# A change to a kernel

A Trainium2 kernel in raw Bass. Each change is traced through the code before it is run; then its result is given, and at the end why.

## The inputs

From the reference program:

~~~python
D_MODEL = 1024
BATCH = 1
SEQ = 512
DEPTH = 2
DEC_BATCH = 8
DEC_SEQ = 1
PAST_LEN = 2048
PAGE_SIZE = 128
N_META = 16
N_MIXERS = 2
N_ATTN_LAYERS = (DEPTH + 1) // 2
N_SSD_LAYERS = DEPTH // 2
N_HEADS = 16
HEAD_DIM = D_MODEL // N_HEADS
N_KV_HEADS = 4
N_IDX_HEADS = 8
IDX_DIM = 64
TOPK_MAX = 256
Q_BLOCK = 128
Q_DIM = N_HEADS * HEAD_DIM
KV_DIM = N_KV_HEADS * HEAD_DIM
QI_DIM = N_IDX_HEADS * IDX_DIM
ATTN_IN_DIM = Q_DIM + 2 * KV_DIM + QI_DIM + IDX_DIM + N_IDX_HEADS
D_INNER = 2 * D_MODEL
SSD_HEAD_DIM = 64
SSD_HEADS = D_INNER // SSD_HEAD_DIM
SSD_GROUPS = 4
HEADS_PER_GROUP = SSD_HEADS // SSD_GROUPS
D_STATE = 128
CONV_W = 4
CONV_DIM = D_INNER + 2 * SSD_GROUPS * D_STATE
SSD_IN_DIM = D_INNER + CONV_DIM + SSD_HEADS
CHUNK = 128
FFN_HIDDEN = 2816
EPS = 1e-6
kernel_name = 'dsa_ssd_macaron_meta_hybrid_step'
~~~

The reference program's inputs, by name, type and shape:

~~~text
x_prompt: float32 [1, 512, 1024]
x_sample: float32 [8, 1, 1024]
cache_k: float32 [1, 161, 128, 4, 64]
cache_v: float32 [1, 161, 128, 4, 64]
cache_kidx: float32 [1, 161, 128, 64]
page_table: int32 [8, 16]
state_ssm: float32 [1, 8, 32, 64, 128]
state_conv: float32 [1, 8, 3, 3072]
meta_tokens: float32 [16, 1024]
norm_ffn_a: float32 [2, 1024]
w_ffn_a_in: float32 [2, 1024, 5632]
w_ffn_a_out: float32 [2, 2816, 1024]
norm_mix: float32 [2, 1024]
norm_ffn_b: float32 [2, 1024]
w_ffn_b_in: float32 [2, 1024, 5632]
w_ffn_b_out: float32 [2, 2816, 1024]
w_attn_in: float32 [1, 1024, 2120]
q_norm: float32 [1, 64]
k_norm: float32 [1, 64]
kidx_norm: float32 [1, 64]
w_attn_out: float32 [1, 1024, 1024]
w_ssd_in: float32 [1, 1024, 5152]
conv_w: float32 [1, 4, 3072]
conv_b: float32 [1, 3072]
dt_bias: float32 [1, 32]
a_log: float32 [1, 32]
d_skip: float32 [1, 32]
gate_norm: float32 [1, 2048]
w_ssd_out: float32 [1, 2048, 1024]
~~~

## The kernel

This version passes the check below. Parts that the changes do not touch are left out, as marked.

~~~python
from contextlib import ExitStack
import numpy as np
import concourse.bass as bass
from concourse import mybir
F32 = mybir.dt.float32
F32R = mybir.dt.float32r
BF16 = mybir.dt.bfloat16
I32 = mybir.dt.int32
U32 = mybir.dt.uint32
ALU = mybir.AluOpType
ACT = mybir.ActivationFunctionType
AX = mybir.AxisListType
# ... lines 13 to 16 left out
META, SEQ, S = 16, 512, 8
# ... lines 18 to 39 left out
BIG = 1e30
GONE = -3e38
# ... lines 42 to 46 left out
def _section(name, count):
    SECTIONS.append((name, sum(c for _, _, c in SECTIONS), count))
# ... lines 49 to 60 left out
BASE = {name: base for name, base, _ in SECTIONS}
COUNT = {name: count for name, _, count in SECTIONS}
# ... lines 63 to 65 left out
class Chain:
# ... lines 67 to 76 left out
    def after(self, n):
        self.eng.wait_ge(self.sem, n)
# ... lines 79 to 85 left out
def build(nc, I, O, upto=99):
# ... lines 87 to 116 left out
    dve_chain, pool_chain, act_chain = sem("dve_chain"), sem("pool_chain"), sem("act_chain")
# ... lines 118 to 126 left out
    bias = sb("bias", [P, 4, T], F32, core_ctx)
# ... lines 128 to 214 left out
    def chunks(eng, count, body, chain=None, per=0):
# ... lines 216 to 231 left out
        def load(i, u, wait=True):
# ... lines 233 to 370 left out
    def dve_normed_out(dve, chain, section, dst, k, count, first=0, tiles=2):
# ... lines 372 to 399 left out
    def pool_sumsq(pool, chain, k, section, tiles=1):
# ... lines 401 to 450 left out
        base = BASE[section] + first
        lo = META if section == "ssd_in" and first == 13 else kept_from(section)
        def body(i, u, norm=None):
            n, slot = base + u, (base + u) % 2
            pe.wait_ge(epilogue_done, i + (n + 1))
            pe.wait_ge(wl_ready, i + (n + 1))
            for kt in range(DT):
                if norm is not None and kt == (NORM_AT if norm else NORM_AT + 1):
                    pe_norm(pe, norm)
                ready(kt)
                for t in range(tiles):
                    c = (kt * 2 + t) * P
                    for w, x in ((wh, xh), (wh, xl), (wl, xh)):
                        for h in range(2):
                            mm = nc.tensor.matmul(acc[:, slot * 4 + 2 * t + h, 0:(N - lo) // 2], w[:, slot, c:c + P],
                                                  x[:, kt, half_of(lo, h)],
                                                  start=(kt == 0 and w is wh and x is xh),
                                                  stop=(kt == DT - 1 and w is wl))
            mm.then_inc(chunk_done, 1)
        count = COUNT[section] if count is None else count
        if norm is None:
            chunks(pe, count, body)
            return
        body(0, 0, norm)
        pe.wait_ge(std_ready, norm + 1)
        body(0, 1)
        with pe.Fori(1, count // 2) as i:
            for u in range(2):
                body(i * 2, u)
    def pe_singles(pe, section, kts, rh, rl, ready):
        base, lo = BASE[section], kept_from(section)
        def body(i, u):
            n, slot = base + u, (base + u) % 2
            pe.wait_ge(epilogue_done, i + (n + 1))
            pe.wait_ge(wl_ready, i + (n + 1))
            for kt in range(kts):
                ready(kt)
                for w, xlow in ((wh, False), (wh, True), (wl, False)):
                    for h in range(2):
                        x = (rl if xlow else rh)(kt)[:, half_of(lo, h)]
                        mm = nc.tensor.matmul(acc[:, slot * 4 + h, 0:(N - lo) // 2], w[:, slot, kt * P:(kt + 1) * P], x,
                                              start=(kt == 0 and w is wh and not xlow),
                                              stop=(kt == kts - 1 and w is wl))
            mm.then_inc(chunk_done, 1)
        chunks(pe, COUNT[section], body)
    def pe_ffn(pe, f, k):
        for g, kts in enumerate(GROUPS):
            pe_pairs(pe, f"in{f}{g}", lambda kt: pe.wait_ge(xl_ready, DT * k + kt + 1), norm=None if g else k)
            pe_singles(pe, f"out{f}{g}", kts, lambda kt: gh[:, kt], lambda kt: gl[:, kt],
                       lambda kt: pe.wait_ge(g_ready, GBASE[f, g] + kt + 1 + CREDIT))
    def ffn_norm_k(f):
        return NORM[f"ffn{f}"]
    kic_loaded, att_in_done = sem("kic_loaded"), sem("att_in_done")
    sp_keys_loaded = [sem("sp_keys_loaded0"), sem("sp_keys_loaded1")]
    pool_loaded = [sem("pool_loaded0"), sem("pool_loaded1")]
    kv_used = sem("kv_used")
    rows_ready = sem("rows_ready")
    consts = sem("consts")
    headsq, headsum, headstd = sem("headsq"), sem("headsum"), sem("headstd")
    turned, turned_copied = sem("turned"), sem("turned_copied")
    dots_done, relu_done, wsum_done = sem("dots_done"), sem("relu_done"), sem("wsum_done")
    sdots_done, sdots_read = sem("sdots_done"), sem("sdots_read")
    count_asked, count_done = sem("count_asked"), sem("count_done")
    sscore_done, sscore_copied = sem("sscore_done"), sem("sscore_copied")
    sside = sem("sside")
    sraw_done, sraw_ready = sem("sraw_done"), sem("sraw_ready")
    qk_done, neg_ready, exp_done = sem("qk_done"), sem("neg_ready"), sem("exp_done")
    pt_done, pt_ready, pv_done = sem("pt_done"), sem("pt_ready"), sem("pv_done")
    mqk_done, mneg_ready, msub_ready, mexp_done = sem("mqk_done"), sem("mneg_ready"), sem("msub_ready"), sem("mexp_done")
    mt_done, mpt_ready, o_done, o_copied = sem("mt_done"), sem("mpt_ready"), sem("o_done"), sem("o_copied")
    rinv_ready, rt_done, rt_ready, r_done, r_used = (sem("rinv_ready"), sem("rt_done"), sem("rt_ready"), sem("r_done"),
                                                     sem("r_used"))
    first_asked, first_done, first_ready = sem("first_asked"), sem("first_done"), sem("first_ready")
    vpad_ready, spart_done, spart_ready = sem("vpad_ready"), sem("spart_done"), sem("spart_ready")
    spv_done, so_ready = sem("spv_done"), sem("so_ready")
    at_xh, at_xl = sem("at_xh"), sem("at_xl")
    sexp_asked, sexp_done = sem("sexp_asked"), sem("sexp_done")
    dve_side = sem("dve_side")
    headrinv, headspread, headread = sem("headrinv"), sem("headspread"), sem("headread")
    spread_ready = sem("spread_ready")
# ... lines 531 to 537 stand in the diff
    SKEYS = NPG + 1
    def wide(ap, w):
        return ap[:, 0:2, 0:w // 2] if w > 512 else ap[:, 0:1, 0:w]
    def flat(ap, w):
        return ap[:, 0:w].rearrange("p (a n) -> p a n", a=2 if w > 512 else 1)
    def half_rows(b):
        return slice(b * HD, (b + 1) * HD)
    def page_of(eng, s, g):
        return eng.value_load(pages[0:1, ds(s * NPG + g, 1)], min_val=0, max_val=POOL - 1)
    def sp_index_pages(sp, g):
        for s in range(S):
            pg = page_of(sp, s, g)
            half = (s % 2) * HD
            dst = kic[half:half + HD, s // 2, ds(g, 1), :].rearrange("p a c -> p (a c)")
            src = I["kidx"][ds(pg, 1)].rearrange("a p c -> p (a c)")
            sp.dma_start(dst, src).then_inc(kic_loaded, 16)
    def sp_keys(sp):
        with sp.Fori(0, S // 2) as i:
            for q in range(2):
                for g in range(NPG // 2):
                    pg = page_of(sp, i * 2 + q, g)
                    if g == 0:
                        sp.wait_ge(kv_used, i * 2 + (q + 1))
                    sp.dma_start(kv[:, q, g * 256:(g + 1) * 256],
                                 I["kpages"][ds(pg, 1)].rearrange("a p c -> p (a c)")).then_inc(sp_keys_loaded[q], 16)
    def pool_keys_values(pool):
        pool.wait_ge(rows_ready, 2)
        krows = I["kpages"].rearrange("a p c -> (a p) c")
        vrows = I["vpages"].rearrange("a (q r) c -> (a q) (r c)", q=8)
        for s in range(S):
            pool.wait_ge(kv_used, s + 1)
            for g in range(NPG // 2, NPG):
                n = s * NPG + g
                nc.gpsimd.indirect_dma_start(kv[:, s % 2, g * 256:(g + 1) * 256], None, krows,
                                             bass.IndirectOffsetOnAxis(krow[:, n:n + 1], 0)).then_inc(pool_loaded[s % 2], 16)
        for s in range(S):
            pool.wait_ge(kv_used, S + s + 1)
            nc.gpsimd.indirect_dma_start(kv[:, s % 2], None, vrows,
                                         bass.IndirectOffsetOnAxis(vrow[:, s:s + 1], 0)).then_inc(pool_loaded[s % 2], 16)
    def pe_attention(pe):
        pe.wait_ge(epilogue_done, BASE["attn_out"] + CREDIT)
        for s in range(S):
            for t in range(VT2):
                c = s * 256 + t * P
                mm = nc.tensor.matmul(acc[0:1, c // 512, c % 512:c % 512 + P], hT[:, V0 + t, T + s:T + s + 1], ident[:],
                                      start=True, stop=True)
        mm.then_inc(turned, 1)
        for c, first, m in VBLOCKS:
            for t in range(VT2):
                nc.tensor.transpose(acc[0:m, 4 + c // 2, (c % 2) * 256 + t * P:(c % 2) * 256 + (t + 1) * P],
                                    hT[:, V0 + t, first:first + m], ident[:])
            first, m = (first, m) if c < 4 else (T, S)
            nc.tensor.transpose(acc[0:m, 7, c * NIH:(c + 1) * NIH],
                                hT[HD:HD + NIH, KI0, first:first + m],
                                ident[HD:HD + NIH, HD:HD + NIH])
        mm = nc.tensor.matmul(acc[:, 7, 64:96], swap[:], hT[:, QI0:QI0 + QIT, T:N], start=True, stop=True)
        mm.then_inc(turned, 1)
        pe.wait_ge(turned_copied, 1)
        for n, t in enumerate(NORMED):
            pe.wait_ge(headsq, n + 1)
            w = pick[:, PICK - 2 * n:PICK - 2 * n + HROWS]
            for h in range(2):
                mm = nc.tensor.matmul(acc[0:HROWS, h, 0:H], w, scr[:, n % 4, h * H:(h + 1) * H],
                                      start=(n == 0), stop=(n == len(NORMED) - 1))
            mm.then_inc(headsum, 1)
        pe.wait_ge(turned_copied, 5)
        mm = nc.tensor.matmul(acc[:, 7, 128:192], ones[0:S, :], wsel[:].rearrange("p s h -> p (s h)"), start=True, stop=True)
        mm.then_inc(turned, 1)
        kicf = kic[:].rearrange("p s g c -> p s (g c)")
        def cached_dots(s0):
            for g in range(NPG):
                for s in (s0, s0 + 1):
                    half = (s % 2) * HD
                    c = (s // 2) * P + g * NIH
                    mm = nc.tensor.matmul(acc[:, 4 + s % 2, c:c + NIH], kicf[half:half + HD, s // 2, g::NPG],
                                          qis[half:half + HD, s, :], start=True, stop=True)
            mm.then_inc(sdots_done, 2)
        pe.wait_ge(kic_loaded, 16 * S * NPG)
        cached_dots(0)
        for i, n in enumerate(SPREADS):
# ... lines 618 to 640 left out
        for j, q0, w in QTILES:
# ... lines 642 to 726 left out
        def meta_qk(k):
            j, a = PACKS[k]
            q0 = QTILES[j - 1][1]
# ... lines 730 to 740 left out
        def qk(n):
            j, a, r = PAIRS[n]
            q0, w = QTILES[j - 1][1], P * j
# ... lines 744 to 768 left out
        def meta_turn(k):
            pe.wait_ge(mexp_done, k + 1)
            if k + 1 < len(PACKS):
# ... lines 772 to 775 left out
        def meta_pv(k):
            a = PACKS[k][1]
# ... lines 778 to 839 left out
    def act_attention(act):
# ... lines 841 to 848 left out
        for j, q0, w in QTILES:
# ... lines 850 to 890 left out
        def out_copy(k):
            j, a = PACKS[k]
            q0 = QTILES[j - 1][1]
# ... lines 894 to 920 left out
        act.wait_ge(r_used, len(PACKS))
        for t in range(QT):
            nc.scalar.activation(xh[:, t], hT[:, t], ACT.Copy).then_inc(at_xh, 1)
    def dve_attention(dve, chain):
# ... lines 925 to 983 left out
        for j, q0, w in QTILES:
# ... lines 985 to 1008 left out
        for e in range(2):
            dots = acc[0:1, 6 + e, e * 256:e * 256 + 32].rearrange("p (s h) -> p s h", h=NIH)
            chain.link(nc.vector.scalar_tensor_tensor(
                own.rearrange("p (s e h) -> p s e h", e=2, h=NIH)[:, :, e], dots, 0.0,
                wib[0:1].rearrange("p (s e) h -> p s e h", e=2)[:, :, e], ALU.max, ALU.mult))
        chain.link(nc.vector.tensor_reduce(scs[0:1, :, NPG], own.rearrange("p (s h) -> p s h", s=S), AX.X, ALU.add))
        chain.link(nc.vector.tensor_scalar(scs[:], scs[:], 0.0, None, ALU.add))
        bits = scs[:].bitcast(I32)
        chain.link(nc.vector.tensor_scalar(kmask[:], bits, 31, -2 ** 31, ALU.arith_shift_right, ALU.bitwise_or))
        chain.link(nc.vector.tensor_tensor(keys[:], bits, kmask[:], ALU.bitwise_xor))
        ukeys, umask = keys[:].bitcast(U32), kmask[:].bitcast(U32)
        chain.link(nc.vector.tensor_scalar(umask, ukeys, 16, None, ALU.logical_shift_right))
        chain.link(nc.vector.tensor_copy(khi[:], umask))
        chain.link(nc.vector.tensor_scalar(umask, ukeys, 0xFFFF, None, ALU.bitwise_and))
        nc.vector.tensor_copy(klo[:], umask).then_inc(sdots_read, 1)
        dve.wait_ge(sdots_read, 1)
        chain.link(nc.vector.memset(cand[:], 2.0 ** 15))
        dve.wait_ge(first_asked, 1)
        nc.vector.tensor_copy(mask0[:], acc[:, 3, 0:META]).then_inc(dve_side, 1)
        groups = acc[:, 3, 256:512].rearrange("p (a b d) -> p a b d", a=2, b=2)
        inb = in_block[:].rearrange("p (r b) -> p r b", b=2)
        for a in range(2):
            ins = nc.vector.tensor_tensor(vpad[a], groups[:, a].unsqueeze(1).broadcast_to([P, REP, 2, HD]),
                                          inb.unsqueeze(3).broadcast_to([P, REP, 2, HD]), ALU.mult)
            ins.then_inc(vpad_ready if a else dve_side, 1)
        dve.wait_ge(vpad_ready, 1)
        s0 = acc[:, 2, 0:2 * META].rearrange("p (a m) -> p a m", a=2)
        chain.link(nc.vector.scalar_tensor_tensor(neg0[:], s0, -QSCALE, mask0[:].unsqueeze(1).broadcast_to([P, 2, META]),
                                                  ALU.mult, ALU.subtract))
        chain.link(nc.vector.tensor_reduce(min0[:], neg0[:], AX.X, ALU.min))
        nc.vector.tensor_tensor(neg0[:], neg0[:], min0[:].unsqueeze(2).broadcast_to([P, 2, META]), ALU.subtract
                                ).then_inc(first_ready, 1)
        hit = prod.rearrange("p s g h -> p (s g h)")[:, 0:S * SKEYS].rearrange("p (s g) -> p s g", s=S)
        def over_groups(ap):
            return ap.unsqueeze(2).broadcast_to([P, S, SKEYS])
        taken = chosen = None
        for j, q0, w in QTILES:
            row = bias[:, j - 1, 0:w]
            def largest():
                if taken:
                    chain.after(taken)
                return chain.mark(nc.vector.max(top8[:], row))
            def take_away(found):
                chain.after(found)
                return chain.mark(nc.vector.match_replace(row, top8[:], row, GONE))
            for r in range(0, TOPK_P // 8, 2):
                n = ((j - 1) * (TOPK_P // 8) + r) // 2
                b = 15 - n % 16
                found = largest()
                if n == 1:
                    dve.wait_ge(first_done, 1)
                    chain.link(nc.vector.tensor_reduce(sum0[:], neg0[:], AX.X, ALU.add))
                    chain.link(nc.vector.reciprocal(sum0[:], sum0[:]))
                    nc.vector.tensor_tensor(neg0[:], neg0[:], sum0[:].unsqueeze(2).broadcast_to([P, 2, META]), ALU.mult
                                            ).then_inc(first_ready, 2)
                if chosen:
                    chain.after(chosen)
                hits = chain.mark(nc.vector.tensor_tensor(hit, khi[:], over_groups(cand[:]), ALU.is_ge))
                taken = take_away(found)
                chain.after(hits)
                with nc.allow_low_precision(reason="counts up to 17 are exact in bfloat16"):
                    nc.vector.tensor_reduce(cnt_b[:], hit, AX.X, ALU.add).then_inc(count_asked, 1)
                found = largest()
                dve.wait_ge(count_done, n + 1)
                stepped = chain.mark(nc.vector.tensor_scalar(step[:], acc[:, 7, 0:S], TOPK_S - 0.5, 2.0 ** b,
                                                             ALU.is_ge, ALU.mult))
                taken = take_away(found)
                chain.after(stepped)
                chosen = chain.mark(nc.vector.scalar_tensor_tensor(
                    cand[:], step[:], -(2.0 ** (b - 1)) if b else -1.0, cand[:], ALU.add, ALU.add))
                if n == 15:
                    chain.after(chosen)
                    chain.link(nc.vector.tensor_tensor(hit, khi[:], over_groups(cand[:]), ALU.subtract))
                    chain.link(nc.vector.tensor_scalar(hit, hit, -1.0, 1.0, ALU.max, ALU.min))
                    nc.vector.scalar_tensor_tensor(khi[:], hit, 65536.0, klo[:], ALU.mult, ALU.add).then_inc(dve_side, 1)
                    chosen = chain.mark(nc.vector.memset(cand[:], 2.0 ** 15))
            chain.after(taken)
            picked = chain.mark(nc.vector.tensor_scalar(row, row, GONE / 1.5, -BIG, ALU.is_gt, ALU.mult))
            if j == 1:
                chain.after(picked)
# ... lines 1089 to 1094 stand in the diff
        def sample_threshold():
            chain.link(nc.vector.tensor_tensor(gt[:], khi[:], over_groups(cand[:]), ALU.is_gt))
            with nc.allow_low_precision(reason="counts up to 17 are exact in bfloat16"):
                nc.vector.tensor_reduce(cnt_b[:], gt[:], AX.X, ALU.add).then_inc(count_asked, 1)
            chain.link(nc.vector.tensor_tensor(rank[:], khi[:], over_groups(cand[:]), ALU.is_equal))
            with nc.allow_low_precision(reason="counts up to 16 are exact in bfloat16"):
                nc.vector.tensor_reduce(tie_b[:], rank[:, :, 0:NPG], AX.X, ALU.add).then_inc(count_asked, 1)
            chain.link(nc.vector.memset(khi[:, :, 0], 0.0))
            for g in range(NPG):
                chain.link(nc.vector.tensor_tensor(khi[:, :, g + 1], khi[:, :, g], rank[:, :, g], ALU.add))
        def sample_mask():
            dve.wait_ge(count_done, 34)
            chain.link(nc.vector.tensor_scalar(step[:], acc[:, 7, 0:S], -1.0, float(TOPK_S), ALU.mult, ALU.add))
            chain.link(nc.vector.tensor_tensor(khi[:, :, 0:NPG], khi[:, :, 0:NPG], acc[:, 7, 16:16 + S].unsqueeze(2).broadcast_to(
                [P, S, NPG]), ALU.add))
            chain.link(nc.vector.tensor_scalar(khi[:, :, NPG], acc[:, 7, 32:32 + S], 1.0, None, ALU.mult))
            chain.link(nc.vector.tensor_tensor(khi[:], khi[:], over_groups(step[:]), ALU.is_lt))
            chain.link(nc.vector.tensor_tensor(khi[:], khi[:], rank[:], ALU.mult))
            chain.link(nc.vector.tensor_tensor(khi[:], khi[:], gt[:], ALU.add))
            chain.link(nc.vector.tensor_scalar(khi[:], khi[:], 1.0, BIG, ALU.subtract, ALU.mult))
            dve.wait_ge(sscore_copied, S + 1)
            chain.link(nc.vector.tensor_tensor(Ss[:], Ss[:], khi[:].unsqueeze(3).broadcast_to([P, S, SKEYS, NH]), ALU.add))
            nc.vector.tensor_reduce(smax3, Ss[:].rearrange("p s g h -> p s h g"), AX.X, ALU.max).then_inc(sside, 1)
        def sample_max():
            dve.wait_ge(sscore_done, S + 1)
            chain.link(nc.vector.tensor_reduce(srow[:], acc[:, 7, P:2 * P], AX.X, ALU.max))
            nc.vector.tensor_scalar(sdiag[:], ident[:], srow[:, 0:1], None, ALU.mult).then_inc(sside, 1)
        def sample_less_max():
            dve.wait_ge(sscore_done, S + 2)
            top = acc[:, 7, 2 * P:3 * P].rearrange("p (s h) -> p s h", s=S)
            for s in range(S):
                ins = nc.vector.tensor_tensor(Ss[:, s], Ss[:, s], top[:, s].unsqueeze(1).broadcast_to([P, SKEYS, NH]), ALU.subtract)
                ins.then_inc(sexp_asked, 1)
        def sample_sum():
            dve.wait_ge(sexp_done, 1)
            nc.vector.tensor_reduce(smax3, Ss[:].rearrange("p s g h -> p s h g"), AX.X, ALU.add).then_inc(sside, 1)
        def sample_scale():
            dve.wait_ge(sscore_done, S + 3)
            nc.vector.reciprocal(srinv[:].rearrange("p s h -> p (s h)"), acc[:, 7, 3 * P:4 * P]).then_inc(sside, 1)
        SAMPLE_STEPS = {0: sample_threshold, 1: sample_mask, 3: sample_max, 4: sample_less_max, 6: sample_sum, 7: sample_scale}
        def meta_masked(k):
            j, a = PACKS[k]
            dve.wait_ge(mqk_done, 2 * k + 2)
            if k >= 2:
                dve.wait_ge(mt_done, k - 1)
            nc.vector.scalar_tensor_tensor(mneg[:, k % 2], acc[:, 6, 0:P].rearrange("p (i m) -> p i m", m=META), -QSCALE,
                                           bias[:, j - 1, 0:META].unsqueeze(1).broadcast_to([P, 2 * REP, META]),
                                           ALU.mult, ALU.subtract).then_inc(mneg_ready, 1)
            dve.wait_ge(mneg_ready, k + 1)
            chain.link(nc.vector.tensor_reduce(mmin[:, k % 2], mneg[:, k % 2], AX.X, ALU.min))
        def masked(u):
            j, a, r = PAIRS[u // 2]
            i, w = 2 * r + u % 2, P * j
            pos = 8 * a + i
            dve.wait_ge(qk_done, u + 1)
            if u >= 6:
                dve.wait_ge(pt_done, u - 5)
            nc.vector.tensor_tensor_reduce(sp3[:, u % 6, 0:w], acc[:, u % 2, 0:w], bias[:, j - 1, META:META + w],
                                           -QSCALE, mmin[:, u // 8 % 2, i:i + 1], ALU.add, ALU.min,
                                           accum_out=rowmin[:, pos:pos + 1]).then_inc(neg_ready, 1)
        def meta_less_min(k):
            a = PACKS[k][1]
            dve.wait_ge(neg_ready, 8 * k + 8)
            nc.vector.tensor_tensor(mneg[:, k % 2], mneg[:, k % 2],
                                    rowmin[:, 8 * a:8 * a + 8].unsqueeze(2).broadcast_to([P, 2 * REP, META]), ALU.subtract
                                    ).then_inc(msub_ready, 1)
        def copy_turned(u):
            j = PAIRS[u // 2][0]
            dve.wait_ge(pt_done, u + 1)
            if u >= 4:
                dve.wait_ge(pv_done, u // 2 - 1)
            nc.vector.tensor_copy(pt4[:, u % 4, 0:P * j], acc[:, 2 + u % 2, 0:P * j]).then_inc(pt_ready, 1)
        def total(k):
            a = PACKS[k][1]
            dve.wait_ge(mexp_done, k + 1)
            dve.wait_ge(exp_done, 8 * k + 8)
            if k >= 2:
                dve.wait_ge(rt_done, k - 1)
            chain.link(nc.vector.tensor_reduce(msum[:], mneg[:, k % 2], AX.X, ALU.add))
            chain.link(nc.vector.tensor_tensor(msum[:], msum[:], rsum[:, 8 * a:8 * a + 8], ALU.add))
            nc.vector.reciprocal(rinv[:, k % 2], msum[:]).then_inc(rinv_ready, 1)
        def scale_out(k):
            j, a = PACKS[k]
            q0 = QTILES[j - 1][1]
# ... lines 1179 to 1873 left out
    def _(sp):
# ... lines 1875 to 1923 left out
    def _(act):
# ... lines 1925 to 1955 left out
    def _(dve):
        chain = Chain(dve, dve_chain)
# ... lines 1958 to 1989 left out
    def _(pool):
        chain = Chain(pool, pool_chain)
# ... lines 1992 to 2009 left out
    def _(pe):
# ... lines 2011 to 2103 left out
~~~

## The check

Each version is built for the chip and then run in the instruction-level simulator with its race detector on. The run must end, and the outputs must be finite and agree with the reference within bounds. A version can fail by a data race, a semaphore race, a deadlock, NaN or inf, wrong values, a read of memory that it has not written, or a refusal by the build. The simulator fills memory that was never written with NaN and refuses most reads of bytes that still belong to an earlier tile. The race detector takes semaphore waits and drains, with what follows from them, as order. Queue order serves between TensorE's matmuls and transposes, except in the row-tile case below; on another engine it does not order a compute instruction's write after an earlier compute instruction's read, whatever the distance. It also counts as data races, when nothing orders them, two engines on one PSUM bank and 32-partition quadrant, reads included; two matmuls from different row tiles of one tiling mode into one bank and quadrant; and two Pool instructions in which different Q7 cores both read or both write the same 16 partitions, the cores being counted from each operand's start partition. A wait on an engine's compute instruction covers its earlier compute instructions. Most reads of SBUF or PSUM bytes last written under another tensor's name are refused, padding included.

## Change 1, to the kernel above

~~~diff
--- before.py
+++ after.py
@@ -531,7 +531,7 @@
     SPREADS = [0, 1, "kid"] + list(range(2, len(NORMED)))
     spread = bias[:].rearrange("p a n -> p (a n)")[0:HROWS, 0:HROWS * HD]
     QTILES = [(j, META + (j - 1) * P, META + j * P) for j in range(1, 5)]
-    PACKS = [(j, a) for j, _, _ in QTILES for a in range(2)]
+    PACKS = [(j, a) for j, _, _ in reversed(QTILES) for a in range(2)]
     PAIRS = [(j, a, r) for j, a in PACKS for r in range(REP)]
     VBLOCKS = [(c, META + c * P, P) for c in range(4)] + [(4, 0, META)]
     QSCALE = HD ** -0.5
@@ -1089,6 +1089,7 @@
                 diag = bias[:, 0, q0:w]
                 nc.vector.tensor_tensor(diag, diag, negm[:], ALU.add).then_inc(dve_side, 1)
             taken = None
+        chain.after(picked)
         chain.after(chosen)
         smax3 = smax[:].rearrange("p (s h) -> p s h", s=S)
         gt = klo
~~~

### Trace

1. The diff, in order. Hunk 1 changes `PACKS` from (1,0),(1,1),…,(4,1) to (4,0),(4,1),(3,0),(3,1),(2,0),(2,1),(1,0),(1,1), and `PAIRS` follows. This reaches `bias`, `sp3`, `pt4`, `mneg`, `mmin`, `rowmin`, `rsum`, the `acc` banks of the prompt attention, and every `q0` looked up through `PACKS` or `PAIRS`. Hunk 2 adds `chain.after(picked)` before `chain.after(chosen)`, a wait on `dve_chain`.

2. Lengths and counts. `PACKS` still has 8 entries and `PAIRS` still 8·REP; with `2 * REP` heads per pack and 8 positions, REP is 4, so there are 32 pairs and u runs 0..63. Waits such as `neg_ready, 8 * k + 8` and `mqk_done, 2 * k + 2` use k and u, not j. Their values do not move, and `r_used, len(PACKS)` is still 8.

3. Query tile lookup. `QTILES` itself is not reversed. For k=0, j=4, `QTILES[j - 1][1]` is 16+384=400; for k=7, j=1, it is 16. `bias[:, j - 1, ...]` picks row 3, then at the end row 0. Is any printed lookup keyed on k where j is meant? None: `q0`, the width and the bias row all come from j.

4. Bounds of `masked`. At u=0, w=512: it reads `acc[:, 0, 0:512]`, one whole 2 KiB bank, and `bias[:, 3, 16:528]`, within T=528. At u=32, j=2, w=256: row 1, columns 16:272. At u=63, j=1, w=128: row 0, columns 16:144, bank 1, sp3 slot 3. All of these rectangles also existed in the old order; only their times differ.

5. Does the first pack now read a bias row too early? The selection loop runs j=1..4 and ends with `picked = chain.mark(nc.vector.tensor_scalar(row, ...))` on `bias[:, 3, 0:528]`. Then `meta_masked(0)` reads `bias[:, 3, 0:META]` and `masked(0)` reads the rest. The Trainium skill's VectorE page says that the drain does not make a same-engine read-after-write safe. `chosen` is marked inside the r loop, before `picked`, so it would not cover it. The added `chain.after(picked)` names exactly the last row write and closes this read.

6. Row 0 is now read last. Its writers are `picked` at j=1 and `tensor_tensor(diag, diag, negm[:], ALU.add).then_inc(dve_side, 1)`, which has no chain mark. The wait on j=4's `picked` covers earlier VectorE instructions by the check's rule, hence `diag` too. Rows 1 and 2 are covered likewise.

7. Can the added wait hang? `picked` has been issued on the same queue before the wait, and its increment depends only on earlier completed work. The later wait for `chosen` has a smaller target on the same counter and passes. No new increment exists.

8. Ring slots. `masked` waits for `pt_done` u-5 before reusing slot u%6: u=6 needs 1, the turn of u=0. `copy_turned` at u=4 needs `pv_done` 1, the pair holding turns 0 and 1. For u=16, the first with j=3, the wait is `pv_done` 7, covering pairs up to 6 and so turn 12, the old owner of slot 0. Shrinking widths write subsets, and the printed readers and writers use `P * j` of their own u. No stale tail is read in the printed lines.

9. Per-pack statistics. `rowmin[:, 8a..8a+7]` is rewritten by each pack with that a, `mmin` alternates on k%2, and `total(k)` reads `rsum[:, 8*a:8*a+8]` after `exp_done` 8k+8. No accumulation crosses query tiles, so reordering alters no sum.

10. Sample work is keyed by step number in `SAMPLE_STEPS`. Its printed PSUM operands lie in bank 7, while the printed prompt operands are banks 0, 1, 2, 3 and 6. A wide first tile fills columns 128:512 of banks 0–3 earlier. The earlier VectorE reads of banks 2 and 3 (`mask0`, `groups`, `s0`) precede `first_ready`; the PE waits on that hand-off stand in left-out lines. Bank conflicts go by whole bank and quadrant, so a wider column range creates no new pair that the narrow tile lacked.

11. Could the early wide tile overwrite an SBUF alias, or need a V block not yet copied? The definitions of `sp3` and `pt4` and the V copies are left out. No printed line shows such an overlap. The outputs of tile 4 being made before those of tile 1 depends on `scale_out`, whose stores are also left out, though its `q0` follows j.

12. Forecast: the riskiest new access is the immediate read of `bias[:, 3]` after its last VectorE write, closed by `chain.after(picked)`. The remaining risk is a left-out aliasing or readiness assumption for the first wide tile. A clean run is the likeliest result.

Verdict before the run: it passes the check (chance of passing: 80 in 100).

### Result

The version passed the check. It also gave the right result on a Trainium2 chip.

## Why change 1 passed

A near version failed with a data race:

~~~text
RaceCondition: Single-core race (core 0)
READ(bias) without proper synchronization with prior op WRITE(bias) which is DVE instruction #539, but this READ is only synchronized with DVE instructions through #538.
Prior Instruction I-4879 : DVE TensorScalarPtr wait:S[dve_chain]>=253 out=[dt.float32@bias_set+1584:[[2112, 128], [1, 528]]] in=[dt.float32@bias_set+1584:[[2112, 128], [1, 528]], -200000000000000000000000000000000000000, -1000000000000000000000000000000] op0=AluOpType.is_gt reverse0=False op1=AluOpType.mult reverse1=False apply_transpose=False is_tensor_scalar_addr=False is_scalar_tensor_tensor=False is_tensor_tensor_scan=False negate_second_output=False  update:S[dve_chain]++1
[cut]
~~~

From that version to this one:

~~~diff
--- before.py
+++ after.py
@@ -1090,4 +1090,5 @@
                 nc.vector.tensor_tensor(diag, diag, negm[:], ALU.add).then_inc(dve_side, 1)
             taken = None
+        chain.after(picked)
         chain.after(chosen)
         smax3 = smax[:].rearrange("p (s h) -> p s h", s=S)
~~~

The delicate place is the hand-over from selecting keys to the first attention pack. The selection loop still ends at j=4, where `picked` rewrites `bias[:, 3, 0:528]`. With `PACKS` reversed, pack 0 is (4,0), so `meta_masked(0)` and `masked(0)` read that same row first.

The last `chosen` is marked before `picked`, so `chain.after(chosen)` leaves that write uncovered. The added `chain.after(picked)` covers it and, by the check's rule, every earlier VectorE write to the four rows.

The near version lacks only that line. Its message names a DVE TensorScalarPtr at `bias_set+1584`; 1584 is 3·528, so this is `picked` of row 3. It is instruction #539 and the read is ordered only through #538, which fits a wait on `chosen`. The part of the message that is printed does not name the reader; it is likely `meta_masked(0)`, the first printed user of row 3.

In the kernel before the change, pack 0 read row 0, finished three selection rounds earlier and covered by `chosen`. Row 3 came last, after further chain waits such as the link in `meta_masked`.

The deciding rule is in the check and the message: VectorE queue order does not count as synchronization. The Trainium skill's VectorE page likewise says that the drain does not secure a same-engine read after a write.

The trace in hindsight. The forecast was right. Step 5 decided it: `chosen` is marked before `picked`, and the added wait names the last write of row 3.

Step 6 is false in "Its writers are `picked` at j=1 and" the `diag` add: `match_replace(row, top8[:], row, GONE)` also writes row 0. It precedes j=4's `picked`, so the closure stands.

The recounted values hold: REP 4, 32 pairs, query start 400, `pv_done` 7 at u=16, slot 3 at u=63.

Steps 8, 10 and 11 leaned on left-out lines: the call order, the PE waits, the aliases of `sp3` and `pt4`, and the V copies and stores. The simulator pass settles those doubts for the check, and the correct chip run shows no harm in that run.

To carry over. When a change reorders consumers of a buffer filled in a loop, find which slice the first consumer now reads, and check that its wait covers the last write of that slice, not merely an instruction marked just before it.
